# A change to a kernel

A Trainium2 kernel in Tile. Each change is traced through the code before it is run; then its result is given, and at the end why.

## The inputs

From the reference program:

~~~python
D_MODEL = 1024
BATCH = 1
SEQ = 256
DEPTH = 2
HGRN_WIDTH = D_MODEL // 2
HGRN_HEAD_DIM = 128
HGRN_HEADS = HGRN_WIDTH // HGRN_HEAD_DIM
HGRN_CHUNK = 64
HGRN_PROJ = 4 * HGRN_WIDTH
RWKV_WIDTH = D_MODEL // 2
RWKV_HEAD_DIM = 64
RWKV_HEADS = RWKV_WIDTH // RWKV_HEAD_DIM
RWKV_DECAY_LORA = 64
RWKV_AAA_LORA = 64
RWKV_GATE_LORA = 128
RWKV_LN_EPS = 64e-5
RWKV_PROJ = 3 * RWKV_WIDTH + RWKV_DECAY_LORA + RWKV_AAA_LORA + RWKV_GATE_LORA
AR_PROJ = HGRN_PROJ + RWKV_PROJ
ATTN_HEADS = 8
ATTN_HEAD_DIM = D_MODEL // ATTN_HEADS
MOBA_BLOCK = 256
MOBA_TOPK = 3
MOBA_QCHUNK = 64
ROPE_THETA = 10000.0
D_FF = 4 * D_MODEL
PLE_DIM = 256
N_EVEN = (DEPTH + 1) // 2
N_ODD = DEPTH // 2
NORM_EPS = 1e-6
DEPTH_2 = 1
CHUNK = 64
D_MIX = D_MODEL
C_CONV = D_MIX // 4
CONV_WIDTH = 31
N_HEADS = 8
HEAD_DIM = 64
D_ATT = N_HEADS * HEAD_DIM
D_Q_LAT = 256
D_KV_LAT = 128
IDX_HEADS = 8
IDX_DIM = 64
TOPK_MAX = 256
Q_BLOCK = 128
C_POOL = D_MIX // 4
POOL_WINDOWS = (2, 4, 8, 16)
N_GROUPS = 4
def setup_inputs(seed=0):
    out = dict(first_inputs(seed))
    for name, value in second_inputs(seed + 1).items():
        if name != "x":
            out[name + "_2"] = value
    return out
def setup_inputs(seed=0):
    import zlib
    import numpy as np
    out = dict(_drawn_inputs(seed))
    spreads = {}
    factors = {'hgrn_lb': 3.672,
     'hgrn_onorm': 2.802,
     'rwkv_w2': 8.0,
     'rwkv_a2': 3.958,
     'rwkv_kk': 8.0,
     'rwkv_ka': 2.883,
     'rwkv_ln_w': 3.048,
     'rwkv_ln_b': 6.899,
     'q_norm': 8.0,
     'k_norm': 8.0,
     'norm1_g_2': 8.0,
     'conv_b_2': 8.0,
     'conv_ln_g_2': 8.0,
     'conv_ln_b_2': 8.0,
     'q_norm_g_2': 8.0,
     'kv_norm_g_2': 8.0,
     'w_uq_2': 3.973,
     'w_uk_2': 3.839,
     'pool_scale_2': 7.923,
     'norm2_g_2': 6.173,
     'router_g_b_2': 8.0,
     'router_e_b_2': 8.0}
    for name, (base, spread) in spreads.items():
        noise = np.random.default_rng([zlib.crc32(name.encode()), seed]).standard_normal(out[name].shape)
        drawn = base * np.exp(spread * noise) if base else spread * noise
        out[name] = jnp.asarray(drawn.astype(out[name].dtype))
    for name, factor in factors.items():
        out[name] = (out[name] * factor).astype(out[name].dtype)
    return out
~~~

## The kernel

This version passes the check below. Parts that the changes do not touch are left out, as marked.

~~~python
from contextlib import ExitStack, nullcontext
import numpy as np
import concourse.bass as bass
import concourse.tile as tile
from concourse import mybir
from concourse._compat import with_exitstack
F32 = mybir.dt.float32
F32R = mybir.dt.float32r
U8 = mybir.dt.uint8
BF16 = mybir.dt.bfloat16
I32 = mybir.dt.int32
AF = mybir.ActivationFunctionType
ALU = mybir.AluOpType
AX = mybir.AxisListType
PSUM = bass.MemoryType.PSUM
S = 256
D = 1024
KT = 8
EPS = 1e-6
BIG = -1e30
# ... lines 21 to 27 stand in the diff
COLS = {}
def _layout_cols():
    o = 0
    for name, n in (("attn_norm0", 8), ("attn_norm1", 8), ("mlp_norm0", 8), ("mlp_norm1", 8), ("mu", 14),
                    ("w0", 4), ("a0", 4), ("k_k", 4), ("k_a", 4), ("r_k", 4), ("lb", 12), ("norm1_g", 8),
                    ("norm2_g", 8), ("cq_g", 2), ("conv_k", 62), ("conv_b", 2), ("conv_ln_g", 2),
                    ("conv_ln_b", 2), ("pool_scale", 2), ("c", 8), ("ln_w", 4), ("ln_b", 4), ("onorm", 4),
                    ("pidx", 1), ("cup", 7), ("clow", 2), ("mod_b", 48)):
        COLS[name] = (o, n)
        o += n
# ... lines 38 to 40 left out
def tile_body(ctx, tc, a, out, stop=None, dbg=None):
    nc = tc.nc
    V, A, G, T = nc.vector, nc.scalar, nc.gpsimd, nc.tensor
    mult, add, sub, amax = ALU.mult, ALU.add, ALU.subtract, ALU.max
    const = ctx.enter_context(tc.tile_pool(name="const", bufs=1))
    keep = ctx.enter_context(tc.tile_pool(name="keep", bufs=1))
    wpool = []
    wsp = []
    mp = []
    last = [None]
    w0 = ctx.enter_context(tc.tile_pool(name="w0", bufs=1))
    pa = ctx.enter_context(tc.tile_pool(name="pa", bufs=4, space=PSUM))
    ppool = []
    def psa():
        return pa.tile([128, 512], F32, name="acc")
# ... lines 56 to 60 left out
        if dbg is not None and name in dbg:
# ... lines 62 to 64 left out
    x = keep.tile([128, 2, D], F32, name="x")
    for tb in range(2):
        nc.sync.dma_start(x[:, tb, :], a["x"][tb * 128:(tb + 1) * 128, :])
    tshift = w0.tile([128, 8, 128], F32, name="tshift", tag="aTh", padded_shape=[128, 16, 128])
# ... lines 69 to 71 left out
    ident = const.tile([128, 128], F32, name="ident")
    V.tensor_scalar(ident, tshift[:, 0, :], cols[:, COLS["pidx"][0]:COLS["pidx"][0] + 1], None, op0=ALU.is_equal)
    ones = const.tile([128, 1], F32, name="ones")
    G.memset(ones, 1.0)
    mhalf = const.tile([128, 16], F32, name="mhalf")
    G.memset(mhalf, -0.5)
    def col(name, i=0, n=1):
        o, _ = COLS[name]
        return cols[:, o + i:o + i + n]
    def row_bcast(pool, name, src, n, eng=None):
        t = pool.tile([128, n], F32, name=name)
        (eng or nc.scalar).dma_start(t, src.partition_broadcast(128))
        return t
    def slab(src, k, n):
        t = wpool[-1].tile([128, k, n], F32, name="w", tag="w", padded_shape=[128, 2048 // n, n])
        last[0] = nc.sync.dma_start(t, src.rearrange("(k p) n -> p k n", p=128))
        return t
    def split_tile(src, k, n, eng=None):
        t = wsp[-1].tile([128, 2, k, n], F32R, name="s", tag="s", padded_shape=[128, 2, 1024 // n, n])
        hi, lo = t[:, 0], t[:, 1]
        A.copy(hi, src)
        (eng or V).tensor_tensor(lo, src, hi, sub)
        return hi, lo
    def split_rows(src, k, n, eng=None):
# ... lines 96 to 98 left out
        for k0 in range(0, k, kk):
            hi, lo = split_tile(t[:, k0:k0 + kk, :], kk, n, eng)
            res += [(hi[:, i, :], lo[:, i, :]) for i in range(kk)]
        return res
    def split_cols(src, n, eng=None):
        t = slab(src, KT, n)
        return [split_tile(t[:, :, c:c + 128], KT, 128, eng) for c in range(0, n, 128)]
    def mm3(p, lhs, rhs, start, stop):
        T.matmul(p, lhs[0], rhs[0], start=start, stop=False)
        T.matmul(p, lhs[1], rhs[0], start=False, stop=False)
        T.matmul(p, lhs[0], rhs[1], start=False, stop=stop)
    def split(dst, i, src, scale=None, bias=None):
        if scale is None:
            A.copy(dst[0], src)
            V.tensor_tensor(dst[1], src, dst[0], sub)
        else:
            A.activation(dst[0], src, AF.Copy, scale=scale)
            V.scalar_tensor_tensor(dst[1], src, scale, dst[0], op0=mult, op1=sub)
    def pair(name):
        return (w0.tile([128, KT, S], F32R, name=name + "h"), w0.tile([128, KT, S], F32R, name=name + "l"))
    def rsqrt_small(outap, inap, scale, eps):
        n = inap.shape[-1]
        G.tensor_scalar(outap, inap, scale, eps, op0=mult, op1=add)
        G.tensor_tensor(outap, outap, mhalf[:, :n], ALU.pow)
    def token_rstd(name):
        ss = w0.tile([128, 2, 2], F32, name="ss", bufs=2)
        rs = keep.tile([128, 2], F32, name=name)
        def part(h):
            for tb in range(2):
                junk = w0.tile([128, 512], BF16, name="junk", bufs=2)
                A.activation(junk, x[:, tb, h * 512:(h + 1) * 512], AF.Square, accum_out=ss[:, h, tb:tb + 1])
        def finish():
            G.tensor_tensor(ss[:, 0], ss[:, 0], ss[:, 1], add)
            rsqrt_small(rs, ss[:, 0], 1.0 / D, EPS)
            return rs, ss[:, 0]
        return part, finish
    def full_rstd(name):
        part, finish = token_rstd(name)
        part(0)
        part(1)
        return finish()
    def transpose_tokens(src, dst, kts, evac):
        for k0 in range(0, len(kts), 2):
            p = psb()
            for i, kt in enumerate(kts[k0:k0 + 2]):
                for tb in range(2):
                    T.transpose(p[:, i * 256 + tb * 128:i * 256 + tb * 128 + 128], src(tb, kt), ident)
            for i, kt in enumerate(kts[k0:k0 + 2]):
# ... lines 147 to 149 left out
    def scaled(i, dst, src, s):
        if i % 2:
            A.activation(dst, src, AF.Copy, scale=s)
        else:
            V.tensor_scalar(dst, src, s, None, op0=mult)
    def plain(i, dst, src):
        if i % 2:
            A.copy(dst, src)
        else:
            V.tensor_copy(dst, src)
# ... lines 160 to 169 left out
    def mm_feat(p, w, act, nk, col0, m=128):
        for k in range(nk):
            T.matmul(p, w[:, k, col0:col0 + m], act[:, k, :], start=(k == 0), stop=(k == nk - 1))
    def mm_feat3(p, w, act, nk):
        for k in range(nk):
            mm3(p, (w[0][:, k, :], w[1][:, k, :]), (act[0][:, k, :], act[1][:, k, :]), k == 0, k == nk - 1)
    def dense_tok(act, nkt, src, ncol, consume, steps=None, mid=None):
        ak = act if callable(act) else lambda i, k, t: act[i][:, k, t]
        for h in range(ncol // 512):
            acc = [psa(), psa()]
            for k0 in range(0, nkt, 4):
                w = split_rows(src[k0 * 128:(k0 + 4) * 128, h * 512:(h + 1) * 512], 4, 512)
                for k in range(k0, k0 + 4):
                    for tb in range(2):
                        ts = slice(tb * 128, tb * 128 + 128)
                        mm3(acc[tb], (ak(0, k, ts), ak(1, k, ts)), w[k - k0], k == 0, k == nkt - 1)
# ... lines 186 to 189 left out
            for tb in range(2):
                consume(tb, h, acc[tb])
    def residual(tb, h, p):
        xs = x[:, tb, h * 512:(h + 1) * 512]
        V.tensor_tensor(xs, xs, p, add)
    def out2(yT, consume, mid):
        acc = [[psa() for tb in range(2)] for h in range(2)]
        def rows(w, h, ks, tbs=range(2)):
            for tb in tbs:
                ts = slice(tb * 128, tb * 128 + 128)
                for k in ks:
                    mm3(acc[h][tb], (yT[0][:, KORD[k], ts], yT[1][:, KORD[k], ts]), w[k % 4], k == 0, k == KT - 1)
# ... lines 202 to 206 left out
        for h in range(2):
            for tb in range(2):
                rows(w[h], h, (6, 7), [tb])
                consume(tb, h, acc[h][tb])
# ... lines 211 to 213 left out
    A.activation(cond, col("c", 0, 8), AF.Tanh, scale=0.5)
    V.scalar_tensor_tensor(cond, cond, 1.0, col("c", 0, 8), op0=add, op1=mult)
    V.tensor_scalar(cond, cond, 0.5, None, op0=mult)
    mc = keep.tile([128, 3, 4, 4], F32, name="mc")
    mcf = mc.rearrange("p g (s h) i -> p (g s) (h i)", s=2)
    def modulation():
        for g in range(3):
            acc = mp[-1].tile([128, 2048], F32, name="macc")
            for k in range(KT):
                w = wm.tile([128, 2048], F32, name="wm", tag="w")
                with tc.issue_after(last[0].ins):
                    nc.sync.dma_start(w, a["mod_w"][k * 128:(k + 1) * 128, g * 2048:(g + 1) * 2048])
                for q in range(4):
                    ac, wq = acc[:, q * 512:(q + 1) * 512], w[:, q * 512:(q + 1) * 512]
# ... lines 228 to 234 left out
            for q in range(4):
                T.matmul(p[32 * q:32 * q + 32, :], ones.to_broadcast([128, 32]), acc[:, q * 512:(q + 1) * 512],
                         start=True, stop=True)
            t = mp[-1].tile([128, 512], F32, name="mrow")
            A.copy(t, p)
            p = psf()
            for i in range(4):
                T.transpose(p[:, i * 128:(i + 1) * 128], t[:, i * 128:(i + 1) * 128], ident)
# ... lines 243 to 245 left out
    def mixer0():
        es = ctx.enter_context(ExitStack())
        R = es.enter_context(tc.tile_pool(name="R0", bufs=1))
        RW = es.enter_context(tc.tile_pool(name="R0w", bufs=2))
# ... lines 250 to 258 left out
        def t2(shape, name):
            return RW.tile(shape, F32, name=name, tag="t2", bufs=5)
        rs, _ = full_rstd("rs0")
        xn = [r4([128, D], f"xn{tb}") for tb in range(2)]
        for tb in range(2):
            V.tensor_scalar(xn[tb], x[:, tb, :], rs[:, tb:tb + 1], None, op0=mult)
# ... lines 265 to 295 left out
        V.tensor_scalar(hw0, col("w0", 0, 8), 0.5, None, op0=mult)
# ... lines 297 to 310 left out
        def tick(n=1):
            for _ in range(n):
                while fills and next(fills[0], fills) is fills:
                    fills.pop(0)
        def proj(c0, use, eng=(None, None), steps=0):
            t = slab(a["w_in_ar"][:, c0:c0 + 256], KT, 256)
            for i in range(2):
                w = split_tile(t[:, :, i * 128:(i + 1) * 128], KT, 128, eng[i])
                p = psa()[:, 0:256]
                mm_feat3(p, w, hT, KT)
                use(i, p)
                tick(steps)
        def shifted(dst, p, t):
            e = RW.tile([128, S + 1], F32, name="ext")
            G.memset(e[:, 0:1], 0.0)
            A.activation(e[:, 1:S + 1], p, AF.Copy, scale=col("mu", t))
# ... lines 327 to 330 left out
        proj(3584, lambda i, p: shifted((wa, gd)[i], p, i))
        A.activation(wa[0:64, :], wa[0:64, :], AF.Tanh)
        A.activation(gd, gd, AF.Tanh, scale=0.5)
        V.tensor_scalar(gd, gd, 0.5, 0.5, op0=mult, op1=add)
# ... lines 335 to 362 left out
        A.activation(Lc, Lc, AF.Exp, scale=-1.0)
# ... lines 364 to 384 left out
        V.tensor_scalar(ta, ta, 0.5, 0.5, op0=mult, op1=add)
# ... lines 386 to 461 left out
        def pairs():
            for b in range(2):
# ... lines 464 to 474 left out
                for j in range(4):
# ... lines 476 to 484 left out
                    for h in range(2):
                        hs = slice(j * 128 + h * 64, j * 128 + h * 64 + 64)
# ... lines 487 to 503 left out
        def levels():
            def first(l, b, hh):
# ... lines 506 to 512 left out
            def then(l, o, Wm):
                hs = slice(o, o + 4)
# ... lines 515 to 523 left out
            last = None
            for l in range(4, 7):
                for b in range(2):
                    for hh in range(2):
# ... lines 528 to 530 left out
                        last = g
# ... lines 532 to 537 left out
        def chain():
            SAs = [t2([128, 512], f"SA{b}") for b in range(2)]
            def inner(b):
                ps = psb()
                for h in range(8):
                    hs = slice(h * 64, h * 64 + 64)
# ... lines 544 to 553 left out
            for h in range(2):
                hs = slice(h * 64, h * 64 + 64)
# ... lines 556 to 565 left out
            for b in range(2):
                py = psb()
                for j in range(4):
# ... lines 569 to 571 left out
                    for h in range(2 * j, 2 * j + 2):
                        hs = slice(h * 64, h * 64 + 64)
# ... lines 574 to 606 left out
        A.activation(hE, hE, AF.Exp, scale=-1.0)
        A.activation(n1, hE, AF.Ln, bias=1.0)
# ... lines 609 to 681 left out
        for b in range(2):
            p = psa()
            for h in range(4):
                hs = slice(h * 128, h * 128 + 128)
# ... lines 686 to 714 left out
    def ffn(l, every, xf, mid):
        es = ExitStack()
        mp.append(es.enter_context(tc.tile_pool(name="mp", bufs=1, reuse_waits="tile")))
        xT, half, finish = xf
        half(1)
        rs, _ = finish()
        rs2 = keep.tile([128, 2], F32, name=f"rsf2{l}")
        G.tensor_tensor(rs2, rs, rs, mult)
        acc = [[psa() for h in range(2)] for tb in range(2)]
# ... lines 724 to 739 left out
        def down(j):
            if j % 2 == 0:
                for i, w in enumerate(split_rows(a["w_down"][l][j * 128:(j + 2) * 128, :], 2, 1024)):
                    wd[j + i] = w
            w, (uh, ul) = wd.pop(j), us.pop(j)
            for tb in range(2):
                ts = slice(tb * 128, tb * 128 + 128)
                for h in range(2):
                    hs = slice(h * 512, h * 512 + 512)
                    mm3(acc[tb][h], (uh[:, ts], ul[:, ts]), (w[0][:, hs], w[1][:, hs]), j == 0, j == 31)
        def finish_half(h):
            w = split_rows(a["w_down"][l][28 * 128:32 * 128, h * 512:(h + 1) * 512], 4, 512)
            for j in range(28, 32):
                uh, ul = us[j]
                for tb in range(2):
                    ts = slice(tb * 128, tb * 128 + 128)
                    mm3(acc[tb][h], (uh[:, ts], ul[:, ts]), w[j - 28], False, j == 31)
                if h and j == 29:
                    mid()
            for tb in range(2):
                xs = x[:, tb, h * 512:(h + 1) * 512]
                V.scalar_tensor_tensor(xs, acc[tb][h], rs2[:, tb:tb + 1], xs, op0=mult, op1=add)
# ... lines 762 to 776 left out
    def ple_rows(l):
        pT = work.tile([128, 2, S], F32, name="pT")
        nc.sync.dma_start(pT, a["pT"][l].rearrange("(k p) t -> p k t", p=128))
        w = slab(a["ple_proj"][l], 2, D)
        gr = work.tile([128, D], F32, name="rowb", bufs=1)
        nc.sync.dma_start(gr, a["ple_norm"][l].partition_broadcast(128))
        pg = work.tile([128, 2, D], F32, name="pg", bufs=1)
        ss = work.tile([128, 2, 2], F32, name="pss")
        rh = keep.tile([128, 2], F32, name=f"rh{l}")
        for tb in range(2):
            for h in range(2):
# ... lines 788 to 791 left out
                junk = work.tile([128, 512], BF16, name="junk2")
                A.activation(junk, p, AF.Square, accum_out=ss[:, tb, h:h + 1])
                V.tensor_tensor(pg[:, tb, h * 512:(h + 1) * 512], p, gr[:, h * 512:(h + 1) * 512], mult)
        G.tensor_tensor(rh, ss[:, :, 0], ss[:, :, 1], add)
        rsqrt_small(rh, rh, 1.0 / D, EPS)
        G.tensor_scalar(rh, rh, 0.5, None, op0=mult)
        return pg, rh
    def ple(l, rows, xf, mid):
        pg, rh = rows
        xT, half, _ = xf
        half(1)
        def gate(tb, h, p):
            th = work.tile([128, 512], F32, name="th")
            A.activation(th, p, AF.Tanh, scale=0.5)
            V.scalar_tensor_tensor(th, th, 1.0, pg[:, tb, h * 512:(h + 1) * 512], op0=add, op1=mult)
            xs = x[:, tb, h * 512:(h + 1) * 512]
            V.scalar_tensor_tensor(xs, th, rh[:, tb:tb + 1], xs, op0=mult, op1=add)
        dense_tok(xT, KT, a["ple_gate"][l], D, gate, mid=mid)
    def attention(oT, xf):
        es = ctx.enter_context(ExitStack())
        R = es.enter_context(tc.tile_pool(name="R1", bufs=1, reuse_waits="tile"))
        RW = es.enter_context(tc.tile_pool(name="R1w", bufs=3, reuse_waits="tile"))
# ... lines 814 to 827 left out
        xT, half, finish = xf
        half(1)
        rs, ss = finish()
        epsx = R.tile([128, 2], F32, name="epsx")
        G.tensor_scalar(epsx, ss, EPS / D, EPS * EPS, op0=mult, op1=add)
        v = R.tile([128, 2, D], F32, name="v")
        qk = {}
        rr = R.tile([128, 2, 2, 8], F32, name="rr")
        def usev(tb, h, p):
            A.activation(v[:, tb, h * 512:(h + 1) * 512], p, AF.Copy, scale=rs[:, tb:tb + 1])
        def useqk(m, half):
            def use(tb, _, p):
                r = rr[:, m, tb, 4 * half:4 * half + 4]
                for h in range(4):
                    junk = RW.tile([128, 128], BF16, name="junk")
                    A.activation(junk, p[:, h * 128:(h + 1) * 128], AF.Square, accum_out=r[:, h:h + 1])
                G.tensor_scalar(r, r, 1.0 / 128, epsx[:, tb:tb + 1], op0=mult, op1=add)
                G.tensor_tensor(r, r, mhalf[:, 0:4], ALU.pow)
                d = qk[m, tb, half] = R.tile([128, 512], F32, name="qk", bufs=8)
                t = RW.tile([128, 512], F32, name="sq", bufs=2)
# ... lines 848 to 861 left out
        def turned(h):
            p = psb()
            for m in range(2):
                for tb in range(2):
                    T.transpose(p[:, m * 256 + tb * 128:m * 256 + tb * 128 + 128],
                                qk[m, tb, h // 4][:, h % 4 * 128:h % 4 * 128 + 128], ident)
            t = RW.tile([128, 512], F32, name="qkT")
            A.copy(t, p)
            state[h] = t
        def probs(h):
# ... lines 872 to 876 left out
            e = state[h] = RW.tile([128, 384], F32, name="e", bufs=4)
            st = RW.tile([128, 12], F32, name="ast", bufs=4)
# ... lines 879 to 885 left out
            A.activation(e[:, 0:128], e[:, 0:128], AF.Exp, scale=r[:, 0:1], bias=st[:, 4:5], accum_out=st[:, 6:7])
            A.activation(e[:, 128:256], e[:, 128:256], AF.Exp, scale=r[:, 1:2], bias=st[:, 5:6], accum_out=st[:, 7:8])
            A.activation(e[:, 256:384], p[:, 256:384], AF.Exp, scale=r[:, 1:2], bias=st[:, 5:6], accum_out=st[:, 8:9])
# ... lines 889 to 892 left out
        def probs_turned(h):
            e = state[h]
            p = psb()
            for i, o in enumerate((0, 2, 1)):
                T.transpose(p[:, i * 128:(i + 1) * 128], e[:, o * 128:(o + 1) * 128], ident)
            eT = state[h] = RW.tile([128, 384], F32, name="eT", bufs=8)
            A.copy(eT, p[:, 0:384])
        def values(h):
            hs, eT = slice(h * 128, h * 128 + 128), state[h]
            p = psb()
            T.matmul(p[:, 0:256], v[:, 0, hs], eT[:, 0:256], start=True, stop=True)
            T.matmul(p[:, 128:256], v[:, 1, hs], eT[:, 256:384], start=False, stop=True, skip_group_check=True)
# ... lines 905 to 927 left out
        dense_tok(xT, KT, a["w_qkv"][:, 2048:3072], D, usev, steps=at_steps(plan))
        return es, at_steps({i: [(values, 4 + i)] for i in range(4)})
    def mod_gate(t, c, halves=(0, 1)):
        for h in halves:
            p = psf()
            for i in range(4):
                T.matmul(p[:, i * 128:(i + 1) * 128], mcf[:, c, 4 * h + i:4 * h + i + 1].to_broadcast([128, 128]),
                         ident, start=True, stop=True)
            A.copy(t[:, h * 512:(h + 1) * 512], p)
    def second(R, mcf, yT, rsx, consts):
        es = ctx.enter_context(ExitStack())
        R2 = es.enter_context(tc.tile_pool(name="R2", bufs=1))
        RW = es.enter_context(tc.tile_pool(name="R2w", bufs=2))
        def t2(shape, name):
            return R2.tile(shape, F32, name=name, tag="t2", bufs=9)
        def tcv(name):
            return R2.tile([128, 2, S], F32, name=name, tag="cv", bufs=2)
        gs = R2.tile([128, 8], F32, name="gs")
        V.scalar_tensor_tensor(gs, mcf[:, 1, :], 1.0, col("norm1_g", 0, 8), op0=add, op1=mult)
        smallw = R2.tile([128, 2304], F32, name="smallw")
# ... lines 948 to 951 left out
        c2 = R2.tile([128, 128 + 512], F32, name="c2")
        nc.sync.dma_start(c2, a["c2"])
        dmask, pinv = c2[:, 0:128], c2[:, 128:640].rearrange("p (i t) -> p i t", i=2)
        kvg = row_bcast(R2, "kvg", a["kv_g"], 128, nc.sync)
        rsx[0](1)
        rs, _ = rsx[1]()
        xn = {}
        for h in range(2):
            for tb in range(2):
                t = xn[tb, h] = t2([128, 2, S], "xn").rearrange("p a b -> p (a b)")
                V.tensor_scalar(t, x[:, tb, h * 512:(h + 1) * 512], rs[:, tb:tb + 1], None, op0=mult)
        hT = pair("xT")
        def ev(kt, p):
            t = RW.tile([128, S], F32, name="hf")
            V.tensor_scalar(t, p, gs[:, kt:kt + 1], mcf[:, 0, kt:kt + 1], op0=mult, op1=add)
            A.copy(hT[0][:, kt, :], t)
            (G if kt % 2 else V).tensor_tensor(hT[1][:, kt, :], t, hT[0][:, kt, :], sub)
        transpose_tokens(lambda tb, kt: xn[tb, kt // 4][:, kt % 4 * 128:(kt % 4 + 1) * 128], None, list(range(KT)), ev)
        def proj(c0, use, eng=None):
            w = split_cols(a["w_z"][:, c0:c0 + 256], 256, eng)
            for i in range(2):
                p = psa()[:, 0:256]
                mm_feat3(p, w[i], hT, KT)
                use(i, p)
        u = R2.tile([128, 2, 30 + S], F32, name="u")
        G.memset(u[:, :, 0:30], 0.0)
        av = tcv("av")
        proj(1024, lambda i, p: A.copy(av[:, i, :], p))
        def useg(i, p):
            th = RW.tile([128, S], F32, name="cgt")
            A.activation(th, p, AF.Tanh, scale=0.5)
            V.scalar_tensor_tensor(u[:, i, 30:], th, 1.0, av[:, i, :], op0=add, op1=mult)
        proj(1280, useg)
        ck = R2.tile([128, S], F32, name="ck")
# ... lines 986 to 988 left out
        wf8 = R2.tile([128, S], F32, name="wf8")
        def use0(i, p):
            if i == 0:
                A.copy(ck, p)
            else:
                V.tensor_copy(kib[0:64, 0, :], p[0:64, :])
                A.copy(kib[64:128, 1, :], p[0:64, :])
                V.tensor_scalar(wf8[64:72, :], p[64:72, :], 512.0 ** -0.5, None, op0=mult)
        proj(0, use0)
        p = psb()
        for tb in range(2):
            T.transpose(p[:, tb * 8:tb * 8 + 8], wf8[64:72, tb * 128:(tb + 1) * 128], ident[64:72, 64:72])
        wit = R2.tile([128, 2, 8], F32, name="wit")
        V.tensor_copy(wit, p[:, 0:16].rearrange("p (b h) -> p b h", b=2))
        moe_prepare(consts, RW.tile([128, 768], F32, name="rt", tag="de", bufs=3))
        p = psb()
        for tb in range(2):
            T.transpose(p[:, tb * 128:(tb + 1) * 128], ck[:, tb * 128:(tb + 1) * 128], ident)
        ks = R2.tile([128, 4], F32, name="ks")
        for tb in range(2):
            junk = RW.tile([128, 128], BF16, name="kj")
            A.activation(junk, p[:, tb * 128:(tb + 1) * 128], AF.Square, accum_out=ks[:, tb:tb + 1])
        rsqrt_small(ks[:, 2:4], ks[:, 0:2], 1.0 / 128, EPS)
        kn = R2.tile([128, 2, 128], F32, name="kn")
        for tb in range(2):
            V.scalar_tensor_tensor(kn[:, tb, :], p[:, tb * 128:(tb + 1) * 128], ks[:, 2 + tb:3 + tb], kvg, op0=mult, op1=mult)
        p = psb()
        for tb in range(2):
            T.transpose(p[:, tb * 128:(tb + 1) * 128], kn[:, tb, :], ident)
        ckT = R2.tile([128, S], F32, name="ckT")
        A.copy(ckT, p[:, 0:256])
        kbd = []
        for j in range(4):
# ... lines 1022 to 1027 left out
            A.copy(t[0:64, 0, :], p[0:64, 0:256])
            A.copy(t[64:128, 1, :], p[64:128, 0:256])
        vv = R2.tile([128, 2, 512], F32, name="vv")
        for b in range(2):
            p = psb()
            T.matmul(p, ckT[:, b * 128:(b + 1) * 128], w_uv, start=True, stop=True)
            A.copy(vv[:, b, :], p)
        qi = R2.tile([128, 4, S], F32, name="qi")
        sel = [R2.tile([128, 128 * (b + 1)], F32, name=f"sc{b}") for b in range(2)]
        for j2 in range(2):
            proj(256 + 256 * j2, lambda i, p: A.copy(qi[:, 2 * j2 + i, :], p))
            for j in (2 * j2, 2 * j2 + 1):
                for b in range(2):
                    nk, sc = 128 * (b + 1), sel[b]
                    p = psb()
                    p2 = p[:, 0:2 * nk].rearrange("p (h k) -> p h k", h=2)
                    T.matmul(p2, qi[:, j, b * 128:(b + 1) * 128], kib[:, :, 0:nk], start=True, stop=True)
                    rel = RW.tile([128, 2, 256], F32, name="rel", tag="de", padded_shape=[128, 2, 384], bufs=3)
                    A.activation(rel[:, :, 0:nk], p2, AF.Relu)
# ... lines 1047 to 1055 stand in the diff
            for r in range(8):
                m8 = RW.tile([128, 8], F32, name="m8")
# ... lines 1058 to 1068 stand in the diff
            A.activation(csq[:, i, :], p, AF.Square)
            A.activation(cg[:, i, :], p, AF.Copy, scale=col("cq_g", i))
        proj(768, usecq)
        rq = R2.tile([128, 2], F32, name="rq")
        p = psb()
        for tb in range(2):
            for i in range(2):
                T.matmul(p[:, tb:tb + 1], csq[:, i, tb * 128:(tb + 1) * 128], ones[:, 0:1], start=(i == 0), stop=(i == 1))
        A.copy(rq, p[:, 0:2])
        rsqrt_small(rq, rq, 1.0 / 256, EPS)
        G.tensor_scalar(rq, rq, 0.125, None, op0=mult)
        qT = R2.tile([128, 4, S], F32, name="qT")
        for j in range(4):
# ... lines 1082 to 1087 stand in the diff
                nk = 128 * (b + 1)
                o = 0 if b == 0 else 128
                p = psa()
                p2 = p[:, 0:2 * nk].rearrange("p (h k) -> p h k", h=2)
                T.matmul(p2, qT[:, j, b * 128:(b + 1) * 128], kbd[j][:, :, 0:nk], start=True, stop=True)
                st = RW.tile([128, 8], F32, name="dst", bufs=4)
                eb = e[:, :, o:o + nk]
                for i in range(2):
                    V.tensor_tensor_reduce(eb[:, i, :], p2[:, i, :], sel[b], 1.0, -3e38, add, amax, st[:, i:i + 1])
                V.tensor_scalar(st[:, 2:4], st[:, 0:2], rq[:, b:b + 1], -1.0, op0=mult, op1=mult)
                for i in range(2):
                    A.activation(eb[:, i, :], eb[:, i, :], AF.Exp, scale=rq[:, b:b + 1], bias=st[:, 2 + i:3 + i],
                                 accum_out=st[:, 4 + i:5 + i])
                V.reciprocal(st[:, 6:8], st[:, 4:6])
                if b == 0:
                    for i in range(2):
                        A.activation(eb[:, i, :], eb[:, i, :], AF.Copy, scale=st[:, 6 + i:7 + i])
                else:
                    V.tensor_tensor(eb, eb, st[:, 6:8, None].to_broadcast([128, 2, nk]), mult)
            return e
        def context(j, e):
            po = psb()
            for i in range(2):
                p = psb()
                for n, o in enumerate((0, 1, 2)):
                    T.transpose(p[:, n * 128:(n + 1) * 128], e[:, i, o * 128:(o + 1) * 128], ident)
                eT = RW.tile([128, 384], F32, name="deT")
                plain(i, eT, p[:, 0:384])
                h = 2 * j + i
                ps = po[i * 64:(i + 1) * 64, :]
                T.matmul(ps[:, 0:256], vv[:, 0, h * 64:(h + 1) * 64], eT[:, 0:256], start=True, stop=True)
                after = T.matmul(ps[:, 128:256], vv[:, 1, h * 64:(h + 1) * 64], eT[:, 256:384], start=False, stop=True,
                                 skip_group_check=True)
            split((yT[0][:, 2 + j, :], yT[1][:, 2 + j, :]), j, po[:, 0:256])
            return after
        gate1 = R.tile([128, D], F32, name="gate1")
        mod_gate(gate1, 2)
        pm = s2[:, :, 16:]
        def pool_mean():
            G.memset(s2[:, :, 0:16], 0.0)
            G.memset(s4[:, :, 0:16], 0.0)
            G.tensor_tensor(s2[:, :, 1:], pe[:, :, 1:], pe[:, :, 0:15 + S], add)
            G.tensor_tensor(s4[:, :, 2:], s2[:, :, 2:], s2[:, :, 0:14 + S], add)
            G.tensor_tensor(s2[:, 1, 4:], s4[:, 1, 4:], s4[:, 1, 0:12 + S], add)
            G.tensor_copy(s2[64:128, 0, :], s4[64:128, 0, :])
            G.tensor_copy(s4[64:128, 1, :], s2[64:128, 1, :])
            G.tensor_tensor(s2[64:128, 1, 8:], s4[64:128, 1, 8:], s4[64:128, 1, 0:8 + S], add)
            G.tensor_tensor(pm, pm, pinv, mult)
            G.tensor_tensor(pm, pm, pe[:, :, 16:], sub)
        def pooled():
            for i in range(2):
# ... lines 1139 to 1144 stand in the diff
        cv2 = tcv("cv2")[:, 0, :]
        for w in range(31):
            order = tc.issue_after(chosen.ins) if w >= W0 else nullcontext()
            with order:
                for i in range(2):
                    uw, kw = u[:, i, w:w + S], ckh[:, i, w:w + 1]
                    if w == 0:
                        V.tensor_scalar(cv[:, i, :], uw, kw, col("conv_b", i), op0=mult, op1=add)
                    elif i == 0 or w < NV:
                        V.scalar_tensor_tensor(cv[:, i, :], uw, kw, cv[:, i, :], op0=mult, op1=add)
                    elif w == NV:
                        A.activation(cv2, uw, AF.Copy, scale=kw)
                    else:
# ... lines 1158 to 1164 stand in the diff
        V.tensor_scalar(hln[:, 2:4], col("conv_ln_b", 0, 2), 0.5, None, op0=mult)
        p = psa()
        for tb in range(2):
            for i in range(2):
                T.transpose(p[:, tb * 256 + i * 128:tb * 256 + (i + 1) * 128], cv[:, i, tb * 128:(tb + 1) * 128], ident)
        ct = tcv("ct")
        bs_ = R2.tile([128, 2, 6], F32, name="bns")
        mv = R2.tile([128, 2, 4], F32, name="mv")
        for tb in range(2):
            V.bn_stats(bs_[:, tb, :], p[:, tb * 256:(tb + 1) * 256])
            V.bn_aggr(mv[:, tb, 0:2], bs_[:, tb, :])
        G.tensor_scalar(mv[:, :, 2], mv[:, :, 1], 1.0, EPS, op0=mult, op1=add)
        G.tensor_tensor(mv[:, :, 2], mv[:, :, 2], mhalf[:, 0:2], ALU.pow)
        for tb in range(2):
            V.tensor_scalar(ct[:, tb, :], p[:, tb * 256:(tb + 1) * 256], mv[:, tb, 0:1], mv[:, tb, 2:3], op0=sub, op1=mult)
        p = psa()
        for i in range(2):
            for tb in range(2):
                T.transpose(p[:, i * 256 + tb * 128:i * 256 + (tb + 1) * 128], ct[:, tb, i * 128:(i + 1) * 128], ident)
        for i in range(2):
            yh = RW.tile([128, S], F32, name="yh", tag="hf")
            th = RW.tile([128, S], F32, name="cgt")
            V.tensor_scalar(yh, p[:, i * 256:(i + 1) * 256], hln[:, i:i + 1], hln[:, 2 + i:3 + i], op0=mult, op1=add)
# ... lines 1188 to 1202 stand in the diff
            V.tensor_tensor(t, p, gate1[:, hs], mult)
            V.tensor_tensor(x[:, tb, hs], x[:, tb, hs], t, add)
        return es, mixres
    def moe_constants(R):
        c3 = R.tile([128, 352], F32, name="c3")
        nc.sync.dma_start(c3, a["c3"])
        iota, tri, base32, gbase, run8, run4, thr = (
            c3[:, o:o + n] for o, n in ((0, 128), (128, 128), (256, 32), (288, 32), (320, 16), (336, 8), (344, 7)))
        rb = row_bcast(R, "rb", a["router_b"], 36, nc.sync)
# ... lines 1212 to 1230 left out
    def moe(consts, mcf, plg, rstd):
        es = ctx.enter_context(ExitStack())
        R3 = es.enter_context(tc.tile_pool(name="R3", bufs=1))
        RW = es.enter_context(tc.tile_pool(name="R3w", bufs=2))
        gs, iota, tri, base32, gbase, run8, run4, thr, rb, rw, rwg, trib, oneb = consts
        sh = mcf[:, 3, :]
        lg = R3.tile([128, 2, 36], F32, name="lg")
        rs, _ = rstd()
        for tb in range(2):
            V.scalar_tensor_tensor(lg[:, tb, :], plg[tb], rs[:, tb:tb + 1], rb, op0=mult, op1=add)
        dump("lg", lg)
        xn = R3.tile([128, 2, D], F32, name="xn3")
        for tb in range(2):
            A.activation(xn[:, tb, :], x[:, tb, :], AF.Copy, scale=rs[:, tb:tb + 1])
        def affine(i, dst, p, kt):
            if i % 2:
                A.activation(dst, p, AF.Identity, scale=gs[:, kt:kt + 1], bias=sh[:, kt:kt + 1])
            else:
                V.tensor_scalar(dst, p, gs[:, kt:kt + 1], sh[:, kt:kt + 1], op0=mult, op1=add)
        gate2 = RM.tile([128, D], F32, name="gate2")
        mod_gate(gate2, 5, [0])
        s1 = R3.tile([128, 2, 8], F32, name="s1")
        t4 = R3.tile([128, 2, 4], F32, name="t4")
        go = R3.tile([128, 2, 4], F32, name="go")
        el = R3.tile([128, 2, 8], F32, name="el")
        t32 = R3.tile([128, 2, 32], F32, name="t32")
        oh = [R3.tile([128, 2, 8], F32, name=f"oh{k}") for k in range(2)]
        cs = R3.tile([128, 16], F32, name="cs")
        OH = R3.tile([128, 2, 2, 32], F32, name="OH")
        M = R3.tile([128, 2, 32], BF16, name="M")
# ... lines 1261 to 1272 left out
        V.scalar_tensor_tensor(el, oh[0], BIG, el, op0=mult, op1=add)
# ... lines 1274 to 1282 left out
        with tc.issue_after(ranked.ins):
            mod_gate(gate2, 5, [1])
        over = R3.tile([128, 2, 2, 32], F32, name="over")
        slot = R3.tile([128, 2, 2], F32, name="slot")
        slot4 = slot.rearrange("p b k -> p (b k)")
        bsel = R3.tile([128, 2, 2], F32, name="bsel")
# ... lines 1289 to 1295 left out
        over2 = R3.tile([128, 2, 2, 32], F32, name="over2")
        rsel = R3.tile([128, 4], F32, name="rsel")
        past = R3.tile([128, 4, 7], F32, name="past")
        fl = R3.tile([128, 4], F32, name="fl")
# ... lines 1300 to 1304 left out
        V.scalar_tensor_tensor(slot4, fl, 992.0, rsel, op0=mult, op1=add)
        dump("slot", slot)
        sg = R3.tile([128, 8, 4], F32, name="sg")
        V.tensor_tensor(sg, slot4[:, None, :].to_broadcast([128, 8, 4]), gbase.rearrange("p (g c) -> p g c", g=8), sub)
        V.scalar_tensor_tensor(s1[:, :, 5:6], s1[:, :, 4:5], 1.0, s1[:, :, 1:2], op0=add, op1=mult)
        gt = R3.tile([128, 2, 2], F32, name="gt3")
# ... lines 1311 to 1313 left out
        more = R3.tile([128, 4], F32, name="more")
        cmax = R3.tile([128, 9], F32, name="cmax")
        cint = R3.tile([128, 1], I32, name="cint")
        def count_rounds():
# ... lines 1318 to 1321 left out
            V.tensor_tensor(cmax[:, 1:8], cmax[:, 0:1].to_broadcast([128, 7]), thr, ALU.is_gt)
            V.tensor_reduce(cmax[:, 8:9], cmax[:, 1:8], AX.X, add)
            V.tensor_copy(cint, cmax[:, 8:9])
            V.tensor_scalar(more, slot4, -1024.0, None, op0=add)
        slots = ([(wm, "w")] * 2 + [(w0, "xTl")] + [(we, "w")] * 4 + [(wpool[-1], "w")] * 3 + [(wsp[-1], "s")] * 4
                 + [(w0, "aTh"), (w0, "aTl"), (w0, "xTh")])
        turn = [0]
        def expert(src):
            pool, tag = slots[turn[0] % len(slots)]
            turn[0] += 1
# ... lines 1332 to 1338 stand in the diff
            for tb in range(2):
                c0, c1 = sl[:, 2 * tb:2 * tb + 1], sl[:, 2 * tb + 1:2 * tb + 2]
                V.tensor_scalar(oo[:, tb, :], iota, c0, None, op0=ALU.is_equal)
                V.scalar_tensor_tensor(oo[:, tb, :], iota, c1, oo[:, tb, :], op0=ALU.is_equal, op1=add)
                V.tensor_scalar(og[:, tb, :], iota, c0, gt[:, tb, 0:1], op0=ALU.is_equal, op1=mult)
                V.tensor_scalar(o2[:, tb, :], iota, c1, gt[:, tb, 1:2], op0=ALU.is_equal, op1=mult)
                V.tensor_tensor(og[:, tb, :], og[:, tb, :], o2[:, tb, :], add)
            xg = RW.tile([128, 8, 128], F32, name="xg")
            for k0 in range(0, 8, 4):
# ... lines 1348 to 1355 left out
            for w in (w1, w3):
# ... lines 1357 to 1363 left out
            th = RW.tile([128, 512], F32, name="mth")
            A.activation(th, hp[0], AF.Tanh, scale=0.5)
# ... lines 1366 to 1368 left out
            for i in range(4):
                T.transpose(p[:, i * 128:(i + 1) * 128], th[:, i * 128:(i + 1) * 128], ident)
            ht = RW.tile([128, 4, 128], F32, name="ht")
            A.copy(ht, p.rearrange("p (i s) -> p i s", i=4))
            p = psb()
            for tb in range(2):
                T.transpose(p[:, tb * 128:(tb + 1) * 128], og[:, tb, :], ident)
            ogT = RW.tile([128, 256], F32, name="ogT", bufs=1)
            A.copy(ogT, p[:, 0:256])
            for h in range(2):
                p = psb()
                for i in range(4):
                    t = expert(w2[:, i * 128:(i + 1) * 128, h * 512:(h + 1) * 512])
                    for e in range(4):
# ... lines 1383 to 1420 stand in the diff
    ppool[:] = [ctx.enter_context(tc.tile_pool(name="pb", bufs=3, space=PSUM)),
                ctx.enter_context(tc.tile_pool(name="pf", bufs=1, space=PSUM))]
    aT, e0 = mixer0()
    e0.close()
    RM = ctx.enter_context(tc.tile_pool(name="RM", bufs=1, reuse_waits="tile"))
    wm = ctx.enter_context(tc.tile_pool(name="wm", bufs=2, reuse_waits="tile"))
    part = modulation()
    xf = x_to_features("xT", col("mlp_norm0", 0, 8), "rsf0")
    dense_tok(aT, KT, a["w_out_ar"], D, residual, mid=lambda: xf[1](0))
# ... lines 1430 to 1432 left out
    work = e1.enter_context(tc.tile_pool(name="work1", bufs=2, reuse_waits="tile"))
    rows = ffn(0, 2, xf, lambda: xp[1](0))
# ... lines 1435 to 1442 left out
    dense_tok(oT, KT, a["w_o"], D, residual, steps=hook, mid=lambda: xg[1](0))
    es.close()
    e1 = ctx.enter_context(ExitStack())
    work = e1.enter_context(tc.tile_pool(name="work2", bufs=2, reuse_waits="tile"))
# ... lines 1447 to 1457 left out
    xT = w0.tile([128, KT, S], F32, name="xT3", tag="xTh")
    plg = []
    def half(h):
        transpose_tokens(lambda tb, kt: x[:, tb, kt * 128:(kt + 1) * 128], xT, list(range(4 * h, 4 * h + 4)),
                         lambda kt, p: plain(kt, xT[:, kt, :], p))
# ... lines 1463 to 1474 left out
def host(inputs):
# ... lines 1476 to 1480 left out
    parts = {
# ... lines 1482 to 1484 left out
        "w0": fcol(g["rwkv_w0"][0]), "a0": fcol(g["rwkv_a0"][0]), "k_k": fcol(g["rwkv_kk"][0]),
# ... lines 1486 to 1521 left out
    d["w_z"] = np.concatenate([w[:, 768:896], ki, w[:, 1472:1480], np.zeros((D, 56), f), w[:, 896:1408], w[:, 512:768], w[:, 0:512], w[:, 1480:1736]], 1)
    pw = np.zeros((128, 2, 128), f)
    for n in range(4):
        r = slice(64 * (n % 2), 64 * (n % 2) + 64)
# ... lines 1526 to 1534 left out
    d["w_out2"] = g["w_out_2"][0].reshape(KT, 128, D)[KORD].reshape(D, D)
    d["router_w"] = np.concatenate([g["router_g_w_2"][0], g["router_e_w_2"][0].reshape(D, 32)], 1)
# ... lines 1537 to 1542 left out
    d["exp_w1"], d["exp_w3"], d["exp_w2"] = g["exp_w1_2"][0], g["exp_w3_2"][0], g["exp_w2_2"][0]
    d["final_g"] = g["final_g_2"]
    return d
def kernel(**inputs):
# ... lines 1547 to 1556 left out
    out = nc.dram_tensor("out_0_dram", (S, D), F32, kind="ExternalOutput").ap()
# ... lines 1558 to 1560 left out
    return r.results[0]["out_0_dram"].reshape(1, S, D)
~~~

## The check

Each version is built for the chip and then run in the instruction-level simulator with its race detector on. The run must end, and the outputs must be finite and agree with the reference within bounds. A version can fail by a data race, a semaphore race, a deadlock, NaN or inf, wrong values, a read of memory that it has not written, or a refusal by the build. The simulator fills memory that was never written with NaN and refuses most reads of bytes that still belong to an earlier tile. Tile gives a tile its slot at its first write; tiles of one tag take their slots in the order in which the code first writes them, while other ready work may be reordered; a deadlock over slots is found when the kernel is built. The race detector takes semaphore waits and drains, with what follows from them, as order. Queue order serves between TensorE's matmuls and transposes, except in the row-tile case below; on another engine it does not order a compute instruction's write after an earlier compute instruction's read, whatever the distance. It also counts as data races, when nothing orders them, two engines on one PSUM bank and 32-partition quadrant, reads included; two matmuls from different row tiles of one tiling mode into one bank and quadrant; and two Pool instructions in which different Q7 cores both read or both write the same 16 partitions, the cores being counted from each operand's start partition. A wait on an engine's compute instruction covers its earlier compute instructions. Most reads of SBUF or PSUM bytes last written under another tensor's name are refused, padding included.

## Change 1, to the kernel above

~~~diff
--- before.py
+++ after.py
@@ -21,7 +21,7 @@
 DECAY = 0.6065306597126334
 NV = 8
 W0 = 31
-KORD = [0, 1, 6, 7, 2, 3, 4, 5]
+KORD = [6, 7, 2, 3, 4, 5, 0, 1]
 PLACE = dict(al=0, bd00=1, bd01=2, bd10=3, bd11=4, rh=5, rx=6, vx=7, vt=8, bkt=9, Ekr0=10, Ekr1=11, Ebr0=12, Ebr1=13,
              bon=14, gt=15, hE=16, n1=17, bc=18, hq=1, hv=2, hg=3, xn0=10, xn1=11, lora=12, Lc=13, eL=14, kp=15, yy0=12, yy1=13, oo=1,
              z2=4, z3=17, ST=6, STx=7)
@@ -1047,9 +1047,9 @@
                     for i in range(2):
                         w = wit[:, b, 2 * j + i:2 * j + i + 1]
                         if j + i == 0:
-                            summed = V.tensor_scalar(sc, rel[:, i, 0:nk], w, None, op0=mult)
+                            V.tensor_scalar(sc, rel[:, i, 0:nk], w, None, op0=mult)
                         else:
-                            summed = V.scalar_tensor_tensor(sc, rel[:, i, 0:nk], w, sc, op0=mult, op1=add)
+                            V.scalar_tensor_tensor(sc, rel[:, i, 0:nk], w, sc, op0=mult, op1=add)
         for b in range(2):
             sc = sel[b]
             V.tensor_tensor(sc[:, 128 * b:], sc[:, 128 * b:], dmask, add)
@@ -1058,11 +1058,6 @@
                 V.max(m8, sc)
                 V.match_replace(sc, m8, sc, -3e38)
             chosen = V.tensor_scalar(sc, sc, -2e38, BIG, op0=ALU.is_gt, op1=mult)
-        pe = R2.tile([128, 2, 16 + S], F32, name="pe")
-        s2 = R2.tile([128, 2, 16 + S], F32, name="s2")
-        s4 = R2.tile([128, 2, 16 + S], F32, name="s4")
-        G.memset(pe[:, :, 0:16], 0.0)
-        proj(1536, lambda i, p: A.copy(pe[:, i, 16:], p))
         cg = t2([128, 2, S], "cg")
         csq = t2([128, 2, S], "csq")
         def usecq(i, p):
@@ -1082,6 +1077,11 @@
             p = psb()[:, 0:256]
             mm_feat(p, w_uq, cg, 2, j * 128)
             A.copy(qT[:, j, :], p)
+        pe = R2.tile([128, 2, 16 + S], F32, name="pe")
+        s2 = R2.tile([128, 2, 16 + S], F32, name="s2")
+        s4 = R2.tile([128, 2, 16 + S], F32, name="s4")
+        G.memset(pe[:, :, 0:16], 0.0)
+        proj(1536, lambda i, p: A.copy(pe[:, i, 16:], p), G)
         def soft(j):
             e = RW.tile([128, 2, 384], F32, name="de", bufs=3)
             for b in range(2):
@@ -1139,6 +1139,16 @@
                 p = psa()
                 T.matmul(p[:, 0:256], pool_w[:, i, :], pm[:, i, :], start=True, stop=True)
                 split((yT[0][:, 6 + i, :], yT[1][:, 6 + i, :]), i, p[:, 0:256], col("pool_scale", i))
+        e = soft(0)
+        for j in range(4):
+            e2 = soft(j + 1) if j < 3 else None
+            after = context(j, e)
+            e = e2
+            if j == 0:
+                pool_mean()
+            if j == 1:
+                with tc.issue_after(after.ins):
+                    pooled()
         ckh = R2.tile([128, 2, 31], F32, name="ckh")
         V.tensor_scalar(ckh, col("conv_k", 0, 62).rearrange("p (i w) -> p i w", i=2), 0.5, None, op0=mult)
         cv = tcv("cv")
@@ -1158,7 +1168,7 @@
                         t = RW.tile([128, S], F32, name="tap", tag="hf")
                         A.activation(t, uw, AF.Copy, scale=kw)
                         G.tensor_tensor(cv2, cv2, t, add)
-        with tc.issue_after(summed.ins):
+        with tc.issue_after(chosen.ins):
             V.tensor_tensor(cv[:, 1, :], cv[:, 1, :], cv2, add)
         hln = R2.tile([128, 4], F32, name="hln")
         V.tensor_scalar(hln[:, 0:2], col("conv_ln_g", 0, 2), 0.5, None, op0=mult)
@@ -1188,15 +1198,6 @@
             A.activation(th, yh, AF.Tanh)
             V.scalar_tensor_tensor(yh, th, 1.0, yh, op0=add, op1=mult)
             split((yT[0][:, i, :], yT[1][:, i, :]), i, yh)
-        pool_mean()
-        e = soft(0)
-        for j in range(4):
-            e2 = soft(j + 1) if j < 3 else None
-            after = context(j, e)
-            e = e2
-            if j == 1:
-                with tc.issue_after(after.ins):
-                    pooled()
         def mixres(tb, h, p):
             t = RW.tile([128, 512], F32, name="mix", tag="de", padded_shape=[128, 768], bufs=3)
             hs = slice(h * 512, h * 512 + 512)
@@ -1332,7 +1333,7 @@
             t = pool.tile([128, 4, 512], F32, name="ew", tag=tag)
             nc.sync.dma_start(t, src.rearrange("e p n -> p e n"))
             return t
-        def group(sl, w1, w3, w2, acc, first, last):
+        def group(sl, w1, w3, w2, acc, first, last, done=None):
             oo = RW.tile([128, 2, 128], F32, name="oo")
             og = RW.tile([128, 2, 128], F32, name="og")
             o2 = RW.tile([128, 2, 128], F32, name="o2", bufs=1)
@@ -1383,38 +1384,62 @@
                         T.matmul(p[32 * e:32 * e + 32, :], ht[:, i, 32 * e:32 * e + 32], t[:, e, :],
                                  start=(i == 0), stop=(i == 3))
                 y = RW.tile([128, 512], F32, name="y3")
-                A.copy(y, p)
+                V.tensor_tensor(y, p, gate2[:, h * 512:(h + 1) * 512], mult)
                 for tb in range(2):
                     T.matmul(acc[tb][h], ogT[:, tb * 128:(tb + 1) * 128], y, start=first, stop=last)
-        def add_moe(acc):
-            for h in range(2):
-                for tb in range(2):
-                    t = RW.tile([128, 512], F32, name="mth")
-                    hs = slice(h * 512, h * 512 + 512)
-                    V.tensor_tensor(t, acc[tb][h], gate2[:, hs], mult)
-                    V.tensor_tensor(x[:, tb, hs], x[:, tb, hs], t, add)
+                    if done:
+                        done(tb, h)
         fg = row_bcast(R3, "fg", a["final_g"], D)
         acc = [[psa() for h in range(2)] for tb in range(2)]
+        for tb in range(2):
+            for h in range(2):
+                T.matmul(acc[tb][h], ident, x[:, tb, h * 512:(h + 1) * 512], start=True, stop=False)
+        ss = R3.tile([128, 2, 2], F32, name="fss")
+        fr = R3.tile([128, 2], F32, name="frs")
+        xf = []
+        def done(tb, h):
+            if not xf:
+                xf[:] = [wsp[-1].tile([128, D], F32, name="xf", tag="s") for i in range(2)]
+            junk = w0.tile([128, 512], BF16, name="junk", bufs=2)
+            A.activation(junk, acc[tb][h], AF.Square, accum_out=ss[:, h, tb:tb + 1])
+            hs = slice(h * 512, h * 512 + 512)
+            V.tensor_tensor(xf[tb][:, hs], acc[tb][h], fg[:, hs], mult)
+            if h == 0 and tb:
+                V.tensor_scalar(ss[:, 0], ss[:, 0], 1.0 / D, EPS, op0=mult, op1=add)
+            if h:
+                V.scalar_tensor_tensor(fr[:, tb:tb + 1], ss[:, 1, tb:tb + 1], 1.0 / D, ss[:, 0, tb:tb + 1], op0=mult, op1=add)
+                G.tensor_tensor(fr[:, tb:tb + 1], fr[:, tb:tb + 1], mhalf[:, 0:1], ALU.pow)
+                V.tensor_scalar(xf[tb][:, 0:512], xf[tb][:, 0:512], fr[:, tb:tb + 1], None, op0=mult)
+                A.activation(xf[tb][:, 512:D], xf[tb][:, 512:D], AF.Copy, scale=fr[:, tb:tb + 1])
+                for i, eng in enumerate((nc.sync, nc.scalar)):
+                    hs = slice(i * 512, i * 512 + 512)
+                    eng.dma_start(out[tb * 128:(tb + 1) * 128, hs], xf[tb][:, hs])
         for g in range(8):
             es4 = slice(4 * g, 4 * g + 4)
-            group(sg[:, g, :], a["exp_w1"][es4], a["exp_w3"][es4], a["exp_w2"][es4], acc, g == 0, g == 7)
+            group(sg[:, g, :], a["exp_w1"][es4], a["exp_w3"][es4], a["exp_w2"][es4], acc, False, g == 7,
+                  done if g == 7 else None)
             if g == 0:
                 count_rounds()
-        add_moe(acc)
+        for tb in range(2):
+            for h in range(2):
+                plain(tb, x[:, tb, h * 512:(h + 1) * 512], acc[tb][h])
         rounds = nc.values_load(cint[0:1, 0:1], min_val=0, max_val=7)
         with tc.If(rounds > 0):
             with tc.For_i(0, rounds, 1):
                 with tc.For_i(0, 32, 4) as e0:
-                    acc = [[psa() for h in range(2)] for tb in range(2)]
+                    acc2 = [[psa() for h in range(2)] for tb in range(2)]
                     es4 = bass.ds(e0, 4)
-                    group(more, a["exp_w1"][es4], a["exp_w3"][es4], a["exp_w2"][es4], acc, True, True)
-                    add_moe(acc)
+                    group(more, a["exp_w1"][es4], a["exp_w3"][es4], a["exp_w2"][es4], acc2, True, True)
+                    for tb in range(2):
+                        for h in range(2):
+                            xs = x[:, tb, h * 512:(h + 1) * 512]
+                            V.tensor_tensor(xs, xs, acc2[tb][h], add)
                     V.tensor_scalar(more, more, -128.0, None, op0=add)
-        rs, _ = full_rstd("rs4")
-        for tb in range(2):
-            o = wsp[-1].tile([128, D], F32, name="o", tag="s")
-            V.scalar_tensor_tensor(o, x[:, tb, :], rs[:, tb:tb + 1], fg, op0=mult, op1=mult)
-            nc.sync.dma_start(out[tb * 128:(tb + 1) * 128, :], o)
+            rs, _ = full_rstd("rs4")
+            for tb in range(2):
+                o = wsp[-1].tile([128, D], F32, name="o", tag="s")
+                V.scalar_tensor_tensor(o, x[:, tb, :], rs[:, tb:tb + 1], fg, op0=mult, op1=mult)
+                nc.sync.dma_start(out[tb * 128:(tb + 1) * 128, :], o)
         es.close()
     wpool.append(ctx.enter_context(tc.tile_pool(name="wp", bufs=3)))
     wsp.append(ctx.enter_context(tc.tile_pool(name="ws", bufs=4)))
~~~

### Trace

1. The hunks, in order.
- `KORD` becomes `[6, 7, 2, 3, 4, 5, 0, 1]`: the k order of `yT` in `out2` and the row order of `w_out2` on the host.
- The name `summed` goes; instructions unchanged.
- `pe`, `s2`, `s4`, the memset and `proj(1536, ...)` move behind the `qT` loop; the split's subtract moves to `G`. Tags "w", "s", "acc".
- The `soft`/`context` loop moves ahead of the convolution; `pool_mean()` runs at `j == 0`. Tags "de", "acc", `psb`, "deT".
- The `cv2` add is issued after `chosen`.
- The old attention loop is removed.
- `group` gains `done`; `y` becomes `p * gate2` on VectorE; `add_moe` goes.
- Four `acc` tiles are seeded with `ident.T @ x`; new `ss`, `fr`, `xf` (tag "s"); `done` squares, scales and stores to `out`.
- `x` is copied from `acc`; the extra rounds use `acc2`; the final norm and a second store move inside `tc.If`.

2. `KORD`. The host forms `w_out_2.reshape(KT, 128, D)[KORD]`, so slab row block k is original block `KORD[k]`, and `rows` pairs it with `yT[0][:, KORD[k], ts]`. For k=0 that is block 6 on both sides, for k=7 block 1. The list remains a permutation. Blocks 0, 1 (convolution), 2 to 5 (`context`) and 6, 7 (`pooled`) are all written inside `second`. Lines 202 to 206 of `out2` are left out; the printed tail `(6, 7)` indexes by k.

3. The moved projection. `(eng or V).tensor_tensor(lo, src, hi, sub)` now runs on GpSimd: `src` is a "w" slab, `hi` and `lo` halves of an "s" tile, all SBUF from partition 0 over 128 partitions, so no PSUM operand reaches Pool and each core stays on its own 16 partitions. A float32r output from `G` also stands in `ev`. `pe[:, :, 0:16]` is set by the memset and `pe[:, i, 16:]` by `A.copy`, both before `pool_mean` in the text.

4. The moved attention loop. Its inputs `qT`, `kbd`, `sel`, `rq`, `vv` are all written above it. Tag "de" has 3 slots: `soft(0)`, `soft(1)` live, `context(0)` frees the first, `soft(2)` takes the third, `soft(3)` reuses the first. Never more than two are pending. `soft` takes one `psa()` per b and drains it at once; `pooled` takes two more. `pm` comes from `pool_mean` at j=0, read by `pooled` at j=1. The "cv" tag (2 slots: `av`, `cv`, `cv2`, `ct`) keeps its order of first writes. `chosen` precedes the `cv2` add in the text, so the new edge points forward and makes no cycle.

5. Seeding. `T.matmul(acc[tb][h], ident, x[...], start=True, stop=False)` writes a full 128 by 512 fp32 bank with the first flag. The Trainium skill, PSUM — Partial Sum Buffer, names an identity matmul with `first_mm` as the sound way to seed, and later matmuls without it add where the bit is set. Groups g=0 to 7 run with `first` False; each bank gets `stop` at g=7. Pool "pa" has 4 slots and all four are held from the seed to the `plain` copies. Did `group` need a fifth? Lines 1348 to 1355 and 1357 to 1363 are left out; the printed allocations are `psb()`, and the four tiles were held across `group` before from the first output matmul on. The seeds wait for earlier "acc" tiles; where `plg` lives is left out, and its read is at the top of `moe`.

6. The gate. Before: x + gate2 · Σ ogT.T y. Now: x + Σ ogT.T (y · gate2). `gate2` is a row broadcast over partitions by `mod_gate`, and it scales the free axis only, so it commutes with the contraction. `V.tensor_tensor(y, p, gate2[...])` has one PSUM input. Both halves are written by `mod_gate(gate2, 5, [0])` and `[1]` above the groups. The `issue_after(ranked.ins)` edge precedes them too.

7. `done` by hand, g=7; h is the outer loop, tb the inner.
- (tb0, h0): `ss[:, 0, 0]`, `xf[0][:, 0:512]`.
- (tb1, h0): `ss[:, 0, 1]`, then `ss[:, 0]` = sum/D + EPS for both columns, both written.
- (tb0, h1): `ss[:, 1, 0]`; `fr[:, 0]` = ss1/D + ss0, raised to −0.5; both halves scaled, stored.
- (tb1, h1): likewise for column 1.
The result is acc · fg · rstd, as in the old tail. ScalarE and VectorE both read the bank of `acc[tb][h]`, which the PSUM page counts as a collision if they overlap; both read one tile under Tile, which serializes two engines on the same bank of a tensor, and no `tile_critical` surrounds them. The later `plain` reads fall under that same tracking.

8. Do the `xf` tiles starve tag "s"? `[128, 1024]` fp32 is 4 KiB, inside the 8 KiB slot. `slots` has 2+1+4+3+4+3 = 17 entries, "s" at positions 10 to 13. The w2 part takes 8 loads a group; the w1/w3 count is in left-out lines. With 8 each it is 24 a group, 192 in all. Group 7 covers turns 168 to 191; its h=1 loads are turns 188 to 191, positions 1 to 4, none on "s". The last "s" turns are 180 to 183, consumed by matmuls before `xf` is first written. Under another count, two `xf` tiles still leave two of four slots, and the h=1 matmuls do not wait on `xf`. No cycle forms. `junk` reuses its existing tag and shape in `w0`.

9. `x` after the groups. The `plain` copies overwrite `x` after the seed matmuls and `xn` read it; these are tracked accesses to one tile. If `rounds` is 0 the early store is final. If it is positive, `acc2` starts fresh with `True, True`, already gated, and is added to `x`. The `acc` slots are released by the `plain` copies before the block.

10. The second store. Inside `tc.If`, `nc.sync.dma_start(out[...], o)` rewrites rows that four earlier DMAs wrote from two queues. The Trainium skill, DMA: Bandwidth & Descriptors, says the same queue gives no order between DMAs; only a completion wait does. `out` is a `dram_tensor`; how Tile tracks it is not printed. The printed lines do give more: the loop back-edges are full barriers with drains, though whether these cover DMAs issued outside the block is not stated, and `o` shares tag "s" with `xf`. The conflict also arises only when `rounds > 0`, which needs an expert above 32 slots; the mean load is 512/32 = 16, with router biases scaled by 8, so it is possible. `full_rstd` inside the block writes `ss` and `rs4` before reading them.

11. Weighing. No step yields a certain fault. The riskiest new access is the rewrite of `out` inside the `If`, conditional on the data and separated from the first stores by `with tc.For_i(0, rounds, 1)` and its barriers. Next comes the double read of `acc`, closed by Tile's bank tracking. The forecast is a pass, with a race on `out` as the likeliest alternative.

Verdict before the run: it passes the check (chance of passing: 72 in 100).

### Result

The version passed the check.

## Why change 1 passed

A near version deadlocked:

~~~text
DeadlockException: Deadlock detected!
Tile ew_10627 (needed by I-10528, BassTileLoopBlock from kernel.py::1428) is waiting for a slot of tag 's' of pool 'ws' (bufs=4); only 2 of that tag's slots are held (by xf_10452, xf_10453), but this control-flow block can't start until as many are free as its body uses.
If the tiles on a line above must be live at the same time, raise bufs= for their tag or give some of them another tag.
  line 1582, in kernel: with _tile.TileContext(nc) as tc:
~~~

From that version to this one:

~~~diff
--- before.py
+++ after.py
@@ -1421,9 +1421,9 @@
             if g == 0:
                 count_rounds()
+        for tb in range(2):
+            for h in range(2):
+                plain(tb, x[:, tb, h * 512:(h + 1) * 512], acc[tb][h])
         rounds = nc.values_load(cint[0:1, 0:1], min_val=0, max_val=7)
         with tc.If(rounds > 0):
-            for tb in range(2):
-                for h in range(2):
-                    V.tensor_copy(x[:, tb, h * 512:(h + 1) * 512], acc[tb][h])
             with tc.For_i(0, rounds, 1):
                 with tc.For_i(0, 32, 4) as e0:
@@ -1438,6 +1438,7 @@
             rs, _ = full_rstd("rs4")
             for tb in range(2):
-                V.scalar_tensor_tensor(xf[tb], x[:, tb, :], rs[:, tb:tb + 1], fg, op0=mult, op1=mult)
-                nc.sync.dma_start(out[tb * 128:(tb + 1) * 128, :], xf[tb])
+                o = wsp[-1].tile([128, D], F32, name="o", tag="s")
+                V.scalar_tensor_tensor(o, x[:, tb, :], rs[:, tb:tb + 1], fg, op0=mult, op1=mult)
+                nc.sync.dma_start(out[tb * 128:(tb + 1) * 128, :], o)
         es.close()
     wpool.append(ctx.enter_context(tc.tile_pool(name="wp", bufs=3)))
~~~

The tightest place is tag "s" of pool "ws" (`bufs=4`). The change puts the two `xf` tiles on it, while `expert` rotates its "ew" tiles through `[(wsp[-1], "s")] * 4`, inside the `For_i` body too.

The deciding rule comes from the message: a control-flow block cannot start until as many slots of a tag are free as its body uses. In the near version the tail of `tc.If` wrote `xf[tb]` again and stored from it, so both `xf` tiles stayed live across the loop. The message shows this: `ew_10627`, needed by the loop block I-10528, waits for tag "s" while `xf_10452` and `xf_10453` hold 2 of the 4 slots. The loop waits for `xf` to be released, and that release follows the loop.

In this version the last accesses to `xf` are the `eng.dma_start(out[...], xf[tb][:, hs])` stores in `done`, ahead of `tc.If`. The tail takes fresh tiles with `o = wsp[-1].tile([128, D], F32, name="o", tag="s")`, first written after the loops. All four slots can be free when the block starts.

Whether `rounds` exceeded 0 in the run is not shown, so the second store to `out` may be not run. The simulator pass settles nothing about the chip.

The trace in hindsight. The outcome was reached without the deciding check. Step 8 examined tag "s" only for the eight static groups; no step asked whether `xf` is released before the `For_i` block, which the fresh `o` tile secures. Its remark "two `xf` tiles still leave two of four slots" is insufficient for a control-flow block, as the message shows. Step 11 ranked the `out` rewrite as riskiest instead.

17 entries, "s" at 10 to 13, turns 180 to 183 recount correctly.

Step 8's 24 loads a group was a guess; steps 2 and 5 rested on unprinted lines. The pass settles the "acc" and "de" slot doubts; the `out` rewrite stays open, `rounds` being unshown.

To carry over. When a change puts a new tile, one that is first written before the block and that the body itself does not use, on a tag that a `For_i` body also draws from, and the body may use all of that tag's slots, check that the tile's last access comes before the block: as the message puts it, the block can't start until as many are free as its body uses. A tile written before the loop and reused after it, in work that depends on the loop, holds its slot throughout.
